# A change to a kernel

A Trainium2 kernel in raw Bass. Each change is traced through the code before it is run; then its result is given, and at the end why.

## The inputs

From the reference program:

~~~python
D_MODEL = 1024
BATCH = 1
SEQ = 256
DEPTH = 2
HEAD_DIM = 64
EPS = 1e-6
DA_HEADS = 4
DA_QK = HEAD_DIM
DA_V = 2 * HEAD_DIM
DA_WIDTH = DA_HEADS * DA_V
Q_BLOCK = 128
ROPE_THETA = 500000.0
ROT_DIM = HEAD_DIM // 4
SC_WIDTH = 256
SC_GROUPS = 4
CONV_W = 3
GLA_HEADS = 4
GLA_DK = 32
GLA_DV = 64
GLA_KW = GLA_HEADS * GLA_DK
GLA_VW = GLA_HEADS * GLA_DV
GLA_GATE_RANK = 16
GLA_GATE_TEMP = 16.0
GLA_CHUNK = 64
MIX_WIDTH = DA_WIDTH + SC_WIDTH + GLA_VW
IN_SIZES = (DA_HEADS * 2 * DA_QK, DA_HEADS * 2 * DA_QK, DA_WIDTH,
            SC_WIDTH, SC_WIDTH, SC_WIDTH,
            GLA_KW, GLA_KW, GLA_VW, GLA_VW, GLA_GATE_RANK)
IN_WIDTH = 3088
PEER_HEADS = 8
PEER_NKEYS = 128
PEER_EXPERTS = PEER_NKEYS * PEER_NKEYS
PEER_HALF = 128
PEER_QDIM = 2 * PEER_HALF
PEER_TOPK = 16
PEER_TOKEN_BLOCK = 128
N_MIXERS = 2
N_ATTN_LAYERS = (DEPTH + 1) // 2
N_RET_LAYERS = DEPTH // 2
NORM_EPS = 1e-6
N_NORMS = 6
D_FF = 2816
DILATED_GROUPS = ((128, 1), (512, 4), (2048, 16))
H_A = 16
def setup_inputs(seed=0):
    out = dict(first_inputs(seed))
    for name, value in second_inputs(seed + 1).items():
        if name != "x":
            out[name + "_2"] = value
    return out
def setup_inputs(seed=0):
    import zlib
    import numpy as np
    out = dict(_drawn_inputs(seed))
    spreads = {}
    factors = {'gla_norm': 3.687, 'norm_ffn': 3.923}
    for name, (base, spread) in spreads.items():
        noise = np.random.default_rng([zlib.crc32(name.encode()), seed]).standard_normal(out[name].shape)
        drawn = base * np.exp(spread * noise) if base else spread * noise
        out[name] = __import__('jax').numpy.asarray(drawn.astype(out[name].dtype))
    for name, factor in factors.items():
        out[name] = (out[name] * factor).astype(out[name].dtype)
    return out
~~~

## The kernel

This version passes the check below. Parts that the changes do not touch are left out, as marked.

~~~python
import concourse.bass as bass
from concourse import mybir
from concourse.alu_op_type import AluOpType as ALU
from contextlib import ExitStack, contextmanager
import math
import numpy as np
f32 = mybir.dt.float32
u32 = mybir.dt.uint32
i32 = mybir.dt.int32
ACT = mybir.ActivationFunctionType
AX = mybir.AxisListType.X
P = 128
SEQ = 256
NT = SEQ // P
D = 1024
KD = D // P
DEPTH = 2
EPS = 1e-6
QH = 4
QK = 64
COL_Q, COL_K, COL_V, COL_B, COL_C, COL_H, COL_GQ, COL_GK, COL_GV, COL_GR, COL_LR = (
    0, 512, 1024, 1536, 1792, 2048, 2304, 2432, 2560, 2816, 3072)
IN_W = 3088
RANK = IN_W - COL_LR
ROT = 8
CHUNK = 64
NCH = SEQ // CHUNK
SUB = CHUNK // 2
GH, GDK, GDV = 4, 32, 64
PH = 8
# ... lines 31 to 37 stand in the diff
FP = 256
NPIECE = FF // FP
NG = 3
AH = 16
ADH = 64
DIL = (1, 4, 16)
RADIUS = 64
NEG = -1e30
NBUCKET = 32
RH = 4
RV = 2048
CH = 512
SLOT = KD * CH
C_ID, C_MASK, C_SEL, C_BD, C_IOTA, C_INV = 0, 128, 384, 388, 644, 660
C_N = 668
R_COS, R_SIN, R_RELF, R_MF, R_RELB, R_MB = 0, 256, 512, 1024, 1536, 2048
R_N = 2560
TOEPW = 576
ROWW = NG * TOEPW
RES = 4
STEPS = SEQ // RES
NBLOCK = 13
WINDOW = 12
PAIRS = AH // 2
COUPLES = PAIRS * NT
KEYS = 2 * SEQ
def constants():
    c = np.zeros((P, C_N), np.float32)
    c[:, C_ID:C_ID + P] = np.eye(P)
    q, k = np.arange(P)[:, None], np.arange(P)[None]
    c[:, C_MASK + P:C_MASK + 2 * P] = np.where(k <= q, 0.0, NEG)
    c[:, C_SEL:C_SEL + GH] = (q // GDK == np.arange(GH)[None]) * np.float32(GDK ** -0.5)
    c[:, C_BD:C_BD + SEQ] = (q // GDK == np.arange(GH * GDV)[None] // GDV)
    c[:, C_IOTA:C_IOTA + TOPK] = np.arange(TOPK)
    c[:, C_INV:C_INV + ROT] = np.float32(500000.0) ** (-np.arange(0, 2 * ROT, 2, dtype=np.float32) / np.float32(2 * ROT))
    r = np.zeros((P, R_N), np.float32)
    inv = (1.0 / (10000.0 ** np.linspace(0.0, 1.0, P, dtype=np.float32))).astype(np.float32)
    ang = inv[:, None] * np.arange(SEQ, dtype=np.float32)[None]
    r[:, R_COS:R_COS + SEQ] = np.cos(ang)
    r[:, R_SIN:R_SIN + SEQ] = np.sin(ang)
    for jt in range(NT):
        rel = np.arange(SEQ)[None] - (jt * P + np.arange(P)[:, None])
        s = slice(jt * SEQ, (jt + 1) * SEQ)
        r[:, R_RELF:R_MF][:, s] = np.maximum(rel, 0)
        r[:, R_MF:R_RELB][:, s] = rel >= 0
        r[:, R_RELB:R_MB][:, s] = np.maximum(-rel, 0)
        r[:, R_MB:R_N][:, s] = rel <= 0
    oh = np.zeros((NBUCKET + 1, ROWW), np.float32)
    groups = [0] * 7 + [1] * 3 + [2] * 3
    ahead = [3 - n for n in range(7)] + 2 * [1 - n for n in range(3)]
    for n in range(NBLOCK):
        dil = DIL[groups[n]]
        rel = RES * (STEPS - 1 - np.arange(2 * STEPS - 1)) + ahead[n]
        half, exact = NBUCKET // 2, NBUCKET // 4
        m = np.abs(rel)
        large = exact + (np.log(np.maximum(m, 1) / exact) / np.log(1024 / exact) * (half - exact)).astype(np.int64)
        large = np.minimum(large, half - 1)
        b = (rel > 0) * half + np.where(m < exact, m, large)
        b = np.where((rel % dil == 0) & (m <= RADIUS * dil), b, NBUCKET)
        oh[b, n * P + np.arange(2 * STEPS - 1)] = 1.0
    return {"tables": c, "ret_tables": r, "bucket_onehot": oh}
class Tally:
    def __init__(self, n=0):
        self.n, self.turns = n, []
    def at(self):
        v = self.n
        for reg, per in self.turns:
            v = reg * per + v
        return v
    def add(self, k=1):
        self.n += k
        return self.at()
    def one(self):
        self.n += 1
        return 1
@contextmanager
def turns(eng, trips, counted):
    with eng.Fori(0, trips) as i:
        before = {t: t.n for t in counted}
        for t, per in counted.items():
            t.turns.append((i, per))
        yield i
        for t, per in counted.items():
            assert t.n - before[t] == per, (t.n - before[t], per)
            t.turns.pop()
            t.n = before[t] + trips * per
PLAN = [("final", 0), ("swiglu", 0), ("dilated", 0), ("swiglu", 1), ("swiglu", 2), ("retention", 0), ("swiglu", 3)]
STAGES = DEPTH * NT
# ... lines 126 to 132 stand in the diff
    (EVEN, (1, 2, 3, 4, 6, 7, 8, 9), (0, 1, 1, 3, 6, 7, 9, 9), (1, 2, 3, 4, 5, 6, 7, 8), (0, 1, 1, 3, 6, 7, 8, 9),
     (1, 2, 4, 5, 6, 7, 8, 8), (0, 1, 3, 4, 6, 7, 8, 9), LATE),
    (EVEN, (0, 1, 3, 5, 7, 7, 8, 9), (0, 0, 3, 4, 4, 6, 7, 9), (1, 2, 3, 4, 5, 6, 7, 8), (1, 2, 4, 5, 6, 7, 9, 9),
     (1, 2, 3, 5, 5, 7, 8, 9), (1, 2, 3, 4, 5, 6, 7, 9), LATE),
    (EVEN, (0, 1, 3, 5, 6, 7, 9, 9), EVEN, EVEN, EVEN, EVEN, EVEN, EVEN))
RANKED = 4
def route_steps(u):
    i, h = divmod(u - 1, PH)
    return ROUTE_STEPS[(0, 1, 1, 2)[i]][h]
def in_u_row(n):
    return SHARED + RING_V <= n < SHARED + RING_V + RING
def u_turn(n):
    return STAGES * PICKS + n - SHARED - RING_V
def v_turn(n):
    return n if n < SHARED + RING_V else n - RING
# ... lines 148 to 154 stand in the diff
    "kdn": 42, "prod0": 42, "rope": 46, "prod1": 48, "lam": 50, "sc0": 63, "states": 64, "sc1": 66, "sm0": 67,
    "intra": 69, "sc2": 72, "inter": 74, "sm1": 75, "sc3": 80, "gstats": 82, "convz": 83, "sm2": 84, "conv": 86,
    "sm3": 89, "stats": 96, "stats2": 97, "o0a": 104, "o1a": 104, "sum2": 104, "normed2": 107, "hT2": 109,
    "tokens": 19, "final": 20, "pre": 24, "early": 28, "mul0": 50, "mul1": 61, "mul2": 74, "mul3": 87}
ACT_AT = {
    "hT": 26, "gate": 33, "p4b": 34, "exps": 36, "trg": 37, "p0b": 46, "decay0": 40, "decay1": 43, "kdn": 48,
    "p1b": 47, "trq": 56, "p5b": 58, "trk": 59, "lam": 60, "sc0": 66, "wts": 66, "sc1": 69, "av0": 71, "p2b": 73,
    "sc2": 75, "pv0": 76, "av1": 79, "p3b": 81, "sc3": 83, "pv1": 84, "trG": 85, "trc": 87, "av2": 88, "pv2": 89,
    "av3": 93, "pv3": 96, "stats": 96, "trO": 100, "hT2": 111, "q0b": 117, "qt0": 118, "qs0": 122, "q1b": 123,
    "qt1": 128, "q2b": 129, "qs1": 131, "qt2": 134, "q3b": 136, "qs2": 137, "qt3": 138, "qs3": 140,
    "tokens": 20, "columns": 35, "silu0": 48, "silu1": 59, "turn0": 63, "silu2": 72, "turn1": 76, "silu3": 85, "turn2": 88, "turn3": 96}
PE_AT = {
    "hT": 26, "tail": 28, "p4a": 30, "gate": 32, "p4b": 32, "trg": 36, "p0a": 37, "p0b": 39, "p1a": 42, "kdn": 47,
    "p1b": 45, "c0": 49, "p5a": 53, "trq": 56, "p5b": 57, "trk": 59, "c1": 60, "sc0": 65, "states": 65, "p2a": 66,
    "sc1": 68, "intra": 69, "av0": 71, "p2b": 72, "sc2": 74, "inter": 75, "pv0": 75, "p3a": 76, "av1": 79, "p3b": 80,
    "sc3": 82, "pv1": 83, "trG": 86, "trc": 87, "av2": 88, "pv2": 89, "o0b": 90, "av3": 93, "o1b": 93, "pv3": 96,
    "trO": 100, "o0a": 102, "o1a": 105, "hT2": 111, "q0a": 113, "q0b": 116, "qt0": 118, "q1a": 119, "qs0": 122,
    "q1b": 122, "q2a": 125, "qt1": 127, "q2b": 128, "qs1": 131, "q3a": 131, "qt2": 134, "q3b": 135, "qs2": 137,
    "qt3": 138, "qs3": 140,
    "columns": 33, "gate0a": 40, "gate0b": 45, "gate1a": 51, "gate1b": 56, "turn0": 61, "gate2a": 64, "gate2b": 69, "turn1": 74,
    "gate3a": 77, "gate3b": 82, "turn2": 87, "turn3": 94}
POOL_AT = {
    "sum": 26, "diff0": 41, "diff1": 44, "inter": 80, "stats": 100, "sum2": 111,
    "final": 22, "pre": 26}
BASE = [-PE_AT["qs0"] - 2, -6] + [PICKS * (i - 1) for i in range(2, STAGES + 1)]
FOR_ACT = ["hT0", "hT1", "p4", "gT", "p0", "p1", "kdT", "qT", "p5", "kT", "a0", "p2", "o0", "a1", "p3", "o1", "ogT", "cT",
           "a2", "o2", "a3", "o3", "oT", "xT0", "xT1", "q0", "t0", "s0", "q1", "t1", "q2", "s1", "t2", "q3", "s2", "t3", "s3"]
OPENING = ["hT0", "hT1", "p4", "gT", "p0", "p1", "qT", "kT", "p2", "kdT", "a0", "o0", "a1", "p5", "o1", "a2", "a3", "o2", "o3",
           "p3", "oT", "cT", "ogT", "xT0", "xT1", "q0", "t0", "s0", "q0b", "t0b", "s0b", "q1", "t1", "q2", "s1", "t2", "q3",
           "s2", "t3", "s3"]
OPENING_BANKS = (4, 2, 6, 3)
OPENING_ORDER = (4, 0, 1, 2, 5, 3)
def act_ring_bank(n):
    return OPENING_BANKS[n % len(OPENING_BANKS)] if n < len(OPENING) else 4 + 2 * (n % 2)
def map_bank(i, h):
    return 7 if i == 0 and h % 2 else 2 * (i % NT)
class Strewn:
    def __init__(self, stage, early, at):
        self.slots = (BASE[i] + at[name] for i in range(STAGES + 1) for name in (stage(i) if i < STAGES else early()))
        self.at = next(self.slots)
    def upto(self, slot):
        while self.at is not None and self.at <= slot:
            self.at = next(self.slots, None)
def program(nc, a, out, scratch, plan):
    ctx = ExitStack()
    with ctx:
        def sb(name, shape, dt=f32):
            return ctx.enter_context(nc.sbuf_tensor(name, shape, dt))
        def sem(name):
            return ctx.enter_context(nc.semaphore(name))
        x = sb("x", [P, NT, D])
        xn = sb("xn", [P, NT, D])
        hT = sb("hT", [P, KD, SEQ])
        grow = sb("grow", [P, 2, D])
        tab = sb("tab", [P, C_N])
        ident = tab[:, C_ID:C_ID + P]
        mask2 = tab[:, C_MASK:C_MASK + SEQ]
        ones = sb("ones", [P, CHUNK])
        mhalf = sb("mhalf", [P, 16])
        st = sb("st", [P, 64])
        junk = sb("junk", [P, D])
        ARENA = 42528
        arena = sb("arena", [P, ARENA])
        pos = [0]
        def part(*shape, at=None):
            if at is not None:
                pos[0] = at
            n = math.prod(shape)
            v = arena[:, pos[0]:pos[0] + n]
            pos[0] += n
            assert pos[0] <= ARENA, pos
            if len(shape) == 1:
                return v
            names = "abcde"[:len(shape)]
            return v.rearrange(f"p ({' '.join(names)}) -> p {' '.join(names)}", **dict(zip(names, shape)))
        w = part(2, SLOT, at=0)
        wh = part(NHALF, HALF, at=0)
        wd = part(3, 2, D, at=2 * SLOT)
        M = part(SUB_BLOCKS, SUB, SUB, at=2 * SLOT)
        assert pos[0] == 2 * SLOT + 4 * D
        def mixer_parts(flat):
            maps = flat[:, 0:4 * SEQ].rearrange("p (a m s) -> p a m s", a=2, m=2)
            heads = flat[:, 5 * SEQ:7 * SEQ].rearrange("p (h n) -> p h n", h=QH)
            return maps, flat[:, 4 * SEQ:5 * SEQ], heads, flat[:, 7 * SEQ:8 * SEQ].rearrange("p (h e) -> p h e", h=GH)
        later_parts = mixer_parts(arena[:, 2 * SLOT:2 * SLOT + 8 * SEQ])
        common = pos[0]
        lamrow = part(DEPTH, 4, QK)
        gainrow = part(DEPTH, P)
        glarow = part(DEPTH, GDV)
        convw = part(DEPTH, 2, 3)
        gatew = part(DEPTH, P)
        gateb = part(DEPTH)
        keyn = part(DEPTH, 2, P)
        wtail = part(DEPTH, KD, RANK)
        keyT = part(2, P)
        trig = part(6, NT, ROT)
        posf = part(NT)
        posi = part(NT).bitcast(i32)
        kint = part(NT, ROT).bitcast(i32)
        lrT = part(P)
        urow = part(RING, D)
        vrow = part(RING_V, D)
        bias_rows = vrow[:, 0:2, :].rearrange("p a n -> p (a n)")
        onehot = vrow[:, 2:4, :].rearrange("p a n -> p (a n)")
        buckets = urow[:, 2, 0:NG * AH]
        opening_parts = mixer_parts(urow[:, 0:2, :].rearrange("p a n -> p (a n)"))
        def v_place(n):
            return urow[:, u_turn(n) % RING, :] if in_u_row(n) else vrow[:, v_turn(n) % RING_V, :]
        kept_place = [arena[:, NHALF * HALF:2 * SLOT]]
        score = part(PH, 2, NKEY)
        rs2 = part(2, NKEY)
        rv = part(2, TOPK)
        rif = part(2, TOPK)
        cand = part(TOPK, TOPK)
        cand2 = part(TOPK * TOPK)
        csc = part(4, TOPK)
        caf = part(2, TOPK)
        oh = part(2, TOPK, TOPK)
        ef = part(2, TOPK)
        eidf = part(TOPK)
        hdot = part(4, TOPK)
        gel = part(4, TOPK)
        gex = part(4, TOPK)
        wgt = part(4, TOPK)
        rsm = part(4, 4)
        ri = part(2, TOPK).bitcast(u32)
        ci = part(TOPK).bitcast(u32)
        cab = part(2, TOPK).bitcast(u32)
        eid = part(4, TOPK).bitcast(u32)
        natural = pos[0]
        proj = part(5 * CH)
        vk = part(NT, CH)
        gT = part(2, P)
        qT = part(2, QH, P)
        kT = part(QH, SEQ)
# ... lines 290 to 295 stand in the diff
        qsel = part(P, GH)
        atT = part(GH, CHUNK)
        kdn = part(P)
        rt = proj[:, 2 * CH:2 * CH + 4 * 16 * ROT].rearrange("p (a b e) -> p a b e", a=4, b=16)
        extra = part(EARLY - 2, SLOT, at=natural)
        hiddenT = part(EARLY, 2, SEQ)
        gated = part(2, FP)
        aN = part(2, SEQ, at=natural)
        aT = part(SEQ)
        cy = part(P)
        qn = part(CH, at=natural + 2 * CH)
        pq = part(4, P)
        hflat = hT[:, :, :].rearrange("p k s -> p (k s)")
        h1 = hflat[:, 0:KD * P].rearrange("p (k s) -> p k s", k=KD)
        diag = hflat[:, KD * P:KD * P + DIAGS * P].rearrange("p (d q) -> p d q", d=DIAGS)
        mid = junk[:, P:2 * P].rearrange("p (a c i) -> p a c i", a=2, c=2)
        qmid = junk[:, CH:CH + SUB * 2 * GH].rearrange("p (i h) -> p i h", h=GH)
        ptmp = part(2, CH, at=common)
        second = pos[0]
        ffh = part(2, 2, SEQ, at=second + D)
        products = part(4, KD // 2, 2, P)
        rowsums = part(4, KD // 2, P)
        tokens = part(2, 2 * NT, 2 * P)
        copies = part(2, 2, 2, 2 * P)
        shared = part(2 * P)
        hidden_sums = part(2, P)
        wd_rest = part(NPIECE - 3, 2, D)
        qk2 = part(2, 3 * KD, SEQ, at=second)
        qT2, kT2 = qk2[:, 0], qk2[:, 1]
        v2 = part(NT, NG * D)
        bias = part(4, WINDOW * STEPS)
        ssc = part(2, KEYS)
        pT2 = part(2, KEYS)
        oT = part(KD, SEQ)
        side_cols = part(4 * 3 * KD // 2 * ADH)
        four_cols = part(4, 2, KD // 2, P, at=SLOT + 5 * KD * P)
        assert pos[0] == second
        own_shared = part(2 * P, at=ARENA - 2 * P)
        wqk = arena[:, SLOT:SLOT + 2 * KD * P].rearrange("p (m k n) -> p m k n", m=2, k=KD)
        wv = arena[:, SLOT + 2 * KD * P:SLOT + 5 * KD * P].rearrange("p (g k n) -> p g k n", g=NG, k=KD)
        rtab = part(R_N, at=second)
        rq = part(KD, SEQ)
        rk = part(KD, SEQ)
        rvals = part(2, NT, CH)
        rgates = part(2, 2, NT, CH)
        dlg = part(8, 2 * RH)
        bns = part(4, 6)
        mv = part(4, 2)
        dec = part(RH, 4, SEQ)
        rp = part(2, 4, SEQ)
        rotating = pos[0]
        rtmp = part(4, RH, SEQ)
        rtk = part(4, RH, SEQ)
        yT = part(2 * KD, SEQ, at=rotating)
        rn = part(2, 4, CH)
        assert pos[0] == rotating + 2 * 4 * RH * SEQ
        part_copies = part(2, 2, 2 * P)
        part_shared = part(2 * P)
        part_cols = part(4, KD // 2, 2 * P, at=2 * SLOT)
        xnflat = xn[:, :, :].rearrange("p t n -> p (t n)")
        row_blocks = xnflat.rearrange("p (i k s) -> p i k s", i=4, k=KD // 2)
        junk4 = junk[:, :].rearrange("p (a b n) -> p a b n", a=2, b=2)
        part_rows = xnflat.rearrange("p (i k s) -> p i k s", i=4, k=KD // 2)
        cells = sb("cells", [P, 4])
        pb = ctx.enter_context(nc.psum_tensor("pb", [P, 8, CH], f32))
        pflat = pb[:, :, :].rearrange("p b n -> p (b n)")
        filled = [sem("bank_filled_for_act"), sem("bank_filled_for_dve")]
        took = [sem("bank_taken_by_act"), sem("bank_taken_by_dve")]
        w_ready = [sem("weights_ready_0"), sem("weights_ready_1")]
        third_ready = sem("weights_in_third_place_ready")
        w_free = [sem("weights_free_0"), sem("weights_free_1")]
        wd_ready = [sem(f"down_weights_ready_{s}") for s in range(3)]
        wd_free = [sem(f"down_weights_free_{s}") for s in range(3)]
        near_ready, far_ready = sem("near_column_differences_ready"), sem("far_column_differences_ready")
        rows_combined = sem("token_combinations_ready")
        first_summed, pair_summed, piece_summed = sem("first_products_summed"), sem("pair_summed"), sem("piece_summed")
        first_copied, pair_copied = sem("first_products_copied"), sem("pair_copied")
        shared_summed, shared_copied = sem("shared_sum_summed"), sem("shared_sum_copied")
        tokens_added, silu_ready = sem("token_rows_added"), sem("silu_ready")
        down_ready = [sem(f"down_weights_of_piece_{j}_ready") for j in range(NPIECE)]
# ... lines 376 to 393 left out
        kept_ready_w = [sem(f"kept_weights_ready_{n}") for n in range(len(KEPT))]
        kept_free = [sem(f"kept_weights_free_{n}") for n in range(len(KEPT))]
# ... lines 396 to 409 left out
        u_ready = [sem(f"u_row_ready_{r}") for r in range(RING)]
        v_ready = [sem(f"v_row_ready_{r}") for r in range(RING_V)]
        tokens_banked = sem("tokens_banked")
        v_added = sem("v_rows_added")
        u_used, v_used, diag_ready = sem("u_rows_used"), sem("v_rows_used"), sem("diagonals_ready")
# ... lines 415 to 445 left out
        for l in range(DEPTH):
# ... lines 447 to 451 left out
            for n, name in enumerate(("lam_q1", "lam_k1", "lam_q2", "lam_k2")):
                params[l].append((a[name][l].partition_broadcast(P), lamrow[:, l, n, :]))
# ... lines 454 to 459 left out
        for l in range(DEPTH):
            for b in range(2):
                params[l].append((a["conv_w"][l][:, b * P:(b + 1) * P].rearrange("j p -> p j"), convw[:, l, b, :]))
# ... lines 463 to 510 left out
        def _(pe):
# ... lines 512 to 572 left out
            def tile_summed(ins):
                ins.then_inc(pe_dve, sums.one())
                mark.setdefault("sums", []).append(sums.n)
# ... lines 576 to 604 left out
            def natural_to_hT(src):
                banks = []
                for c in range(KD // 2):
                    pe.wait_ge(took[c % 2], given[c % 2].add(1))
                    banks.append(ring(c % 2))
# ... lines 610 to 650 left out
            def half_chunk(o, part, first=0, between=None, kept=None):
# ... lines 652 to 658 left out
                else:
                    n, L, last = kept
                    pe.wait_ge(kept_ready_w[n], 16 * (L + 1))
                    wk = kept_place[n].rearrange("p (k n) -> p k n", n=CH)
# ... lines 663 to 711 left out
            def stage(i):
# ... lines 713 to 715 left out
                def kept_half(matrix, c, part):
                    piece = (matrix, c, part)
                    return (KEPT.index(piece), L, t == NT - 1) if piece in KEPT else None
# ... lines 719 to 1127 left out
            def weighted_row(n):
# ... lines 1129 to 1133 left out
                if in_u_row(n):
                    pe.wait_ge(u_ready[u_turn(n) % RING], 16 * (u_turn(n) // RING + 1))
                else:
                    pe.wait_ge(v_ready[v_turn(n) % RING_V], 16 * (v_turn(n) // RING_V + 1))
                for half in range(1 if n >= SHARED else 2):
                    ins = nc.tensor.matmul(pb[:, 2 * t + half, :], diag[:, n % DIAGS, :],
                                           v_place(n)[:, half * CH:(half + 1) * CH],
                                           start=n % PICKS == 0, stop=(n + 1) % PICKS == 0 or half == 1 and n + 1 == SHARED)
                ins.then_inc(v_used, 1)
# ... lines 1143 to 1195 left out
            def first_block():
                mixers = Strewn(stage, early, PE_AT)
                mixers.upto(-1)
                for n in range(STAGES * PICKS + LAG_SUM):
                    if n >= LAG_SUM:
                        weighted_row(n - LAG_SUM)
                    mixers.upto(n)
            summed_pieces, stages_mixed = [0], [0]
            def swiglu():
# ... lines 1205 to 1221 left out
                def opening(j, between=None):
                    s = used[j] = next_slot()
                    n = filledw[s].add(32)
                    mark.setdefault("pieces", []).append((s, n))
# ... lines 1226 to 1351 left out
                def by_tile():
# ... lines 1353 to 1359 left out
                    mark["tile1"].append(given[0].n)
# ... lines 1361 to 1389 left out
            def dilated():
# ... lines 1391 to 1402 left out
                def group(kind, pair):
# ... lines 1404 to 1409 left out
                    before = 4 * sum((g[0] == "four") == (kind == "four") for g in groups)
# ... lines 1411 to 1432 left out
                    groups.append((kind, pair, given[0].n, given[1].n, filledw[slot].n))
                    if c == 0:
                        pe.wait_ge(row_blocks_ready, 2)
                    pe.wait_ge(ready, before + 2)
# ... lines 1437 to 1440 left out
                    pe.wait_ge(ready, before + 4)
# ... lines 1442 to 1448 left out
                def projections(step, pair):
# ... lines 1450 to 1452 left out
                    elif step == 1:
                        pe.wait_ge(w_ready[1], filledw[1].add(80))
                        group("near", pair)
                        marks.append((given[0].n, given[1].n))
                    elif not sevenfold(pair):
                        values(step - 2)
                        if step == 3:
                            spent[0] = 1
                            marks.append((given[0].n, given[1].n))
                    elif step == 2:
                        group("values", pair)
                        marks.append((given[0].n, given[1].n))
# ... lines 1465 to 1502 left out
                for v in range(COUPLES):
                    for i in range(2):
                        pe.wait_ge(dve_pe, from_dve.add(1))
                        transpose_into(0, [ssc[:, i, j * P:(j + 1) * P] for j in range(4)])
                        turned.append(given[0].n)
# ... lines 1508 to 1514 left out
            def retention():
                values, heads = [], []
                def seven_products(turned=False):
# ... lines 1518 to 1543 left out
                    chunks.append((s, filledw[s].n, given[0].n, given[1].n))
# ... lines 1545 to 1563 left out
                values.append((given[0].n, given[1].n))
                for n in range(4):
                    seven_products(turned=True)
                    mark.setdefault("keys_queries", []).append((given[0].n, given[1].n))
# ... lines 1568 to 1592 left out
                def turned(h):
# ... lines 1594 to 1597 left out
                    heads.append((given[0].n, given[1].n))
                for h in range(RH):
                    if h:
                        seven_products()
                        values.append((given[0].n, given[1].n))
# ... lines 1603 to 1631 left out
        def _(dve):
# ... lines 1633 to 1761 left out
            def stage(i):
# ... lines 1763 to 1960 left out
                def opening():
# ... lines 1962 to 1996 left out
                    for c in range(2):
# ... lines 1998 to 2000 left out
                        mark.setdefault("opening_rows", []).append(got.at() + 2)
# ... lines 2002 to 2091 left out
            def added(i):
                t = i % NT
                dve.wait_ge(v_used, (i + 1) * PICKS)
# ... lines 2095 to 2099 left out
            def route(u):
# ... lines 2101 to 2104 left out
                if u >= 4:
                    dve.wait_ge(v_used, (u - 3) * TOPK)
# ... lines 2107 to 2165 left out
            def dot(n):
                row = urow[:, n % RING, :]
                dve.wait_ge(u_ready[n % RING], 16 * (n // RING + 1))
# ... lines 2169 to 2202 left out
            def early():
# ... lines 2204 to 2208 left out
                rows.append(gains_row())
# ... lines 2210 to 2212 left out
                rows.append(gains_row())
# ... lines 2214 to 2217 left out
            def first_block():
# ... lines 2219 to 2241 left out
                for n in range(SHARED, STAGES * PICKS):
                    if in_u_row(n):
                        dve.wait_ge(u_ready[u_turn(n) % RING], 16 * (u_turn(n) // RING + 1))
                    else:
                        dve.wait_ge(v_ready[v_turn(n) % RING_V], 16 * (v_turn(n) // RING_V + 1))
                    if n > SHARED:
                        dve.wait_ge(v_added, n - SHARED)
                    V.scalar_tensor_tensor(out=x[:, NT - 1, CH:D], in0=v_place(n)[:, CH:D],
                                           scalar=wgt[:, (heads - 1) % 4, n % TOPK:n % TOPK + 1], in1=x[:, NT - 1, CH:D],
                                           op0=ALU.mult, op1=ALU.add).then_inc(v_added, 1)
                dve.wait_ge(v_added, TOPK)
# ... lines 2253 to 2416 left out
            def dilated():
# ... lines 2418 to 2454 left out
                def group_sums(kind, pair):
# ... lines 2456 to 2471 left out
                    mark.setdefault("group_pairs_added", []).append(sums_added.n)
# ... lines 2473 to 2548 left out
            def retention():
# ... lines 2550 to 2580 left out
                def add_pairs(c, dst):
# ... lines 2582 to 2592 left out
                    mark.setdefault("pairs_added", []).append(added.n)
# ... lines 2594 to 2615 left out
                for h in range(RH):
                    if h:
                        dsts.append(rvals[:, h % 2].rearrange("p t (a n) -> p (t a) n", a=2))
                    for d in range(2):
                        dsts.append(rgates[:, h % 2, d].rearrange("p t (a n) -> p (t a) n", a=2))
# ... lines 2621 to 2766 left out
        def _(act):
# ... lines 2768 to 3073 left out
            def diagonal(n):
                u, k = divmod(n, TOPK)
                act.wait_ge(wgt_ready, u + 1)
                if n >= DIAGS:
                    act.wait_ge(v_used, n - DIAGS + 1)
# ... lines 3079 to 3103 left out
            def first_block():
# ... lines 3105 to 3108 left out
                for n in range(STAGES * PICKS):
# ... lines 3110 to 3112 left out
                    if n >= LAG_DIAG:
                        diagonal(n - LAG_DIAG)
# ... lines 3115 to 3118 left out
                for n in range(STAGES * PICKS - LAG_DIAG, STAGES * PICKS):
# ... lines 3120 to 3361 left out
        def _(pool):
# ... lines 3363 to 3367 left out
                n = rows[0]
                rows[0] += 1
                if n < n_norms and not still_there(n):
                    pool.dma_start(grow[:, n % 2, :], gains[n].partition_broadcast(P)).then_inc(grow_ready[n % 2], 16)
            def root(dst, src, n):
                G.tensor_tensor(dst, src, mhalf[:, 0:n], ALU.pow).then_inc(pool_dve, 1)
            used = Tally()
            def next_gains():
                pool.wait_ge(gains_used, used.add(1))
                load_gains()
            def norms_by_tile(last=False):
                for t in range(NT):
                    pool.wait_ge(dve_pool, from_dve.add(1))
                    root(st[:, 4 + t:5 + t], st[:, 2 + t:3 + t], 1)
                    if not last:
                        pool.wait_ge(dve_pool, from_dve.add(1))
                        root(st[:, 14 + t:15 + t], st[:, 6 + t:7 + t], 1)
                if not last:
                    load_gains()
                    next_gains()
            def stage(i):
                def rooted(dst, src, n):
                    pool.wait_ge(dve_pool, from_dve.add(1))
                    root(dst, src, n)
                def causal(c):
                    pool.wait_ge(dve_pool, from_dve.add(1))
                    m = slice(2 * c, 2 * c + 2)
                    G.affine_select(out=M[:, m], in_=M[:, m], compare_op=ALU.is_ge, fill=masked, base=0,
                                    pattern=[[0, 2], [1, SUB], [-1, SUB]], channel_multiplier=0).then_inc(pool_act, 1)
                if i == 0:
                    rooted(st[:, 4:5], st[:, 2:3], 1)
                    load_gains()
                    causal(0)
                    causal(1)
                    rooted(st[:, 40:44], st[:, 40:44], 4)
                    rooted(st[:, 48:52], st[:, 48:52], 4)
                    pool.wait_ge(bias_taken, 4)
                    pool.dma_start(scratch[:, 0:NBLOCK * P], bias_rows[0:AH, 0:NBLOCK * P]).then_inc(toep_stored, 16)
                    rooted(st[:, 60:61], st[:, 59:60], 1)
                    load_gains()
                    return
                yield "sum"
                rooted(st[:, 4:5], st[:, 2:3], 1)
                load_gains()
                for c in range(2):
                    yield f"diff{c}"
                    causal(c)
                yield "inter"
                rooted(st[:, 48:52], st[:, 48:52], 4)
                yield "stats"
                rooted(st[:, 40:44], st[:, 40:44], 4)
                yield "sum2"
                rooted(st[:, 4:5], st[:, 2:3], 1)
                load_gains()
            def early():
                yield "final"
                pool.wait_ge(dve_pool, from_dve.add(1))
                root(st[:, 4:5], st[:, 2:3], 1)
                load_gains()
                yield "pre"
                pool.wait_ge(dve_pool, from_dve.add(1))
                root(st[:, 4:5], st[:, 2:3], 1)
            table_u = a["peer_u"].rearrange("l e d -> (l e) d")
            table_v = a["peer_v"].rearrange("l e d -> (l e) d")
            def gather_u(n):
                u, k = divmod(n, TOPK)
                if k == 0:
                    pool.wait_ge(eid_ready, u + 1)
                if n >= RING:
                    pool.wait_ge(u_used, n - RING + 1)
                G.indirect_dma_start(
                    out=urow[:, n % RING, :], out_offset=None, in_=table_u,
                    in_offset=bass.IndirectOffsetOnAxis(ap=eid[:, u % 4, k:k + 1], axis=0)
                ).then_inc(u_ready[n % RING], 16)
            def gather_v(n):
                u, k = divmod(n, TOPK)
                if n == 0:
                    pool.wait_ge(toep_stored, 16)
                if in_u_row(n):
                    pool.wait_ge(u_used, u_turn(n) - RING + 1)
# ... lines 3448 to 3457 stand in the diff
                    in_offset=bass.IndirectOffsetOnAxis(ap=eid[:, u % 4, k:k + 1], axis=0)
                ).then_inc(ready, 16)
            def first_block():
                mixers = Strewn(stage, early, POOL_AT)
                mixers.upto(-1)
                for n in range(STAGES * PICKS):
                    gather_u(n)
                    if n >= LAG_V:
                        gather_v(n - LAG_V)
                    mixers.upto(n)
                for n in range(STAGES * PICKS - LAG_V, STAGES * PICKS):
                    gather_v(n)
            def dilated():
                def side_differences(kind, pair):
                    c = next(c for c, g in enumerate(mark["groups"]) if g[0:2] == (kind, pair))
                    q, cols = (near_quarter, near_cols) if kind == "near" else (value_quarter, value_cols)
                    sides = [g for g in mark["groups"][0:c] if g[0] != "four"]
                    pool.wait_ge(w_ready[1], mark["groups"][c][4])
                    if sides:
                        pool.wait_ge(filled[1], sides[-1][3])
                    n = 4 * len(sides)
                    G.tensor_tensor(cols[:, 0], q(0, 1), q(0, 0), ALU.subtract).then_inc(side_ready, 1)
                    G.tensor_tensor(cols[:, 1], q(1, 1), q(0, 1), ALU.subtract).then_inc(side_ready, 1)
                    pool.wait_ge(side_ready, n + 1)
                    G.tensor_tensor(cols[:, 2], q(1, 1), cols[:, 0], ALU.subtract).then_inc(side_ready, 1)
                    pool.wait_ge(side_ready, n + 3)
                    G.tensor_tensor(cols[:, 3], q(1, 0), cols[:, 2], ALU.subtract).then_inc(side_ready, 1)
                for pair in range(PAIRS):
                    side_differences("near", pair)
                    if sevenfold(pair):
                        side_differences("values", pair)
                norms_by_tile()
            def retention():
                pool.dma_start(rtab[:], a["ret_tables"]).then_inc(rtab_ready, 16)
                pool.dma_start(dlg[:, 0, :], a["ret_decay_logit_2"].rearrange("o d h -> (o d h)").partition_broadcast(P)
                               ).then_inc(rtab_ready, 16)
                for h in range(RH):
                    pool.wait_ge(dve_pool, from_dve.add(1))
                    root(st[:, 8:12], st[:, 2:6], 4)
                norms_by_tile()
            masked = pool.to_reg(NEG)
            G.memset(mhalf[:], -0.5).then_inc(pool_set, 3)
            pool.wait_ge(pool_set, 3)
            load_gains()
            pool.wait_ge(tab_ready, 16)
            first_block()
            for name, L in plan:
                if name == "final":
                    for _ in range(2):
                        pool.wait_ge(dve_pool, from_dve.add(1))
                        root(st[:, 5:6], st[:, 3:4], 1)
                    load_gains()
                    next_gains()
                elif name == "swiglu":
                    norms_by_tile(last=(name, L) == PLAN[-1])
                elif name == "dilated":
                    dilated()
                else:
                    retention()
        @block.sync
        def _(sp):
            slot, fills, downs = [0], [Tally(), Tally()], [Tally(), Tally(), Tally()]
            def fill(parts):
                s = slot[0]
                slot[0] ^= 1
                n = fills[s].add(1)
                if not isinstance(n, int) or n > 1:
                    sp.wait_ge(w_free[s], n)
                for off, n, src in parts:
                    dst = w[:, s, off:off + n].rearrange("p (k n) -> p k n", k=src.shape[1])
                    sp.dma_start(dst, src).then_inc(w_ready[s], 16)
            def chunk(mat, col, row=0):
                v = mat[row:row + D, :].rearrange("(k p) n -> p k n", p=P)
                return [(0, KD * CH, v[:, :, bass.ds(col, CH)] if not isinstance(col, int) else v[:, :, col:col + CH])]
            def fill_third(place, mat, col, row=0):
                for off, n, src in chunk(mat, col, row):
                    sp.dma_start(place.rearrange("p (k n) -> p k n", k=KD), src).then_inc(third_ready, 16)
            halves = [0]
            def wide_half(mat, piece):
                n, s = halves[0], halves[0] % NHALF
# ... lines 3538 to 3541 left out
            def half(mat, c, part, piece, i):
                src = mat[part * (D // 2):(part + 1) * (D // 2), c * CH:(c + 1) * CH].rearrange("(k p) n -> p k n", p=P)
                if piece in KEPT:
                    k = KEPT.index(piece)
# ... lines 3546 to 3549 left out
                    sp.dma_start(kept_place[k].rearrange("p (k n) -> p k n", n=CH), src).then_inc(kept_ready_w[k], 16)
# ... lines 3551 to 3560 left out
            def first_block():
# ... lines 3562 to 3579 left out
                for k in range(len(KEPT)):
# ... lines 3581 to 3693 left out
~~~

## The check

Each version is built for the chip and then run in the instruction-level simulator with its race detector on. The run must end, and the outputs must be finite and agree with the reference within bounds. A version can fail by a data race, a semaphore race, a deadlock, NaN or inf, wrong values, a read of memory that it has not written, or a refusal by the build. The simulator fills memory that was never written with NaN and refuses most reads of bytes that still belong to an earlier tile.

## Change 1, to the kernel above

~~~diff
--- before.py
+++ after.py
@@ -31,7 +31,7 @@
 NKEY = 128
 TOPK = 16
 RING = 6
-RING_V = 6
+RING_V = 4
 EARLY = 4
 DIAGS = 8
 FF = 2816
@@ -126,7 +126,7 @@
 BANKED = 26
 PICKS = PH * TOPK
 SHARED = STAGES * PICKS - TOPK
-LAG_V, LAG_DIAG, LAG_SUM = 17, 16, 19
+LAG_V, LAG_DIAG, LAG_SUM = 19, 16, 19
 EVEN = (2, 3, 4, 5, 6, 7, 8, 9)
 LATE = (7, 7, 8, 8, 9, 9, 10, 10)
 ROUTE_STEPS = (
@@ -148,7 +148,7 @@
 HALF = KD // 2 * CH
 NHALF = 3
 IN_ORDER = (4, 0, 1, 5, 2, 3)
-KEPT = (("q", 3, 1), ("q", 3, 0),)
+KEPT = (("q", 3, 1), ("q", 3, 0), ("q", 2, 1))
 SUB_BLOCKS = CHUNK * NT // SUB
 DVE_AT = {
     "xupd": 18, "sum": 20, "normed": 22, "tail": 27, "gate": 30, "scan": 33, "diff0": 34, "diff1": 37, "glaq": 40,
@@ -290,6 +290,7 @@
         bT = part(2, P)
         zc = part(2, P + 2)
         stt = part(NCH, SEQ)
+        kept_place.append(part(HALF))
         kept_place.append(part(HALF))
         sgr = part(GH, GDV)
         zg, lg, cb, eb, qb, kd = (part(P) for _ in range(6))
@@ -3448,10 +3449,11 @@
                     ready = u_ready[u_turn(n) % RING]
                 else:
                     m = v_turn(n)
-                    if m >= RING_V:
-                        pool.wait_ge(v_used, m - RING_V + 1)
-                    if m - RING_V >= SHARED:
-                        pool.wait_ge(v_added, m - RING_V - SHARED + 1)
+                    before = m - RING_V + (RING if m >= SHARED + 2 * RING_V else 0)
+                    if before >= 0:
+                        pool.wait_ge(v_used, before + 1)
+                    if before >= SHARED:
+                        pool.wait_ge(v_added, before - SHARED + 1)
                     ready = v_ready[m % RING_V]
                 G.indirect_dma_start(
                     out=v_place(n), out_offset=None, in_=table_v,
~~~

### Trace

1. The diff in order.
   - `RING_V` 6 → 4: `vrow`, the `v_ready` list, `in_u_row`, `u_turn`, `v_turn`, and every arena offset after `vrow`.
   - `LAG_V` 17 → 19: where Pool issues `gather_v`.
   - `KEPT` gains `("q", 2, 1)`: a third `kept_ready_w` and `kept_free`, and a weight half kept between the tiles of a layer.
   - One more `kept_place.append(part(HALF))` after `stt`.
   - `gather_v` computes `before`, the previous pick in the same row, and waits on `v_used` and `v_added` with it.

2. Constants. STAGES = 4, PICKS = 128 and SHARED = 496, so picks run 0..511. `in_u_row` is now 500..505. `u_turn(500) = 512` and `u_turn(505) = 517`. `v_turn(n)` is n below 500; picks 506..511 become turns 500..505.

3. Does `before` name the true last occupant?
   - n = 3: m = 3, before = -1, no ring wait, row unused.
   - n = 4: before = 0, `v_used` ≥ 1.
   - n = 250: before = 246, `v_used` ≥ 247, row 2; pick 246 is also in row 2.
   - n = 499: before = 495, `v_used` ≥ 496.
   - n = 506: m = 500, row 0, before = 496; waits `v_used` ≥ 497 and `v_added` ≥ 1.
   - n = 509: m = 503, before = 499; waits `v_used` ≥ 500 and `v_added` ≥ 4.
   - n = 510: m = 504 = SHARED + 2·RING_V, before = 504 - 4 + 6 = 506. Turn 500 was indeed pick 506. Waits `v_used` ≥ 507 and `v_added` ≥ 11.
   - n = 511: before = 507; waits 508 and 12.
   PE increments `v_used` once per pick in order, and DVE reaches `v_added` = n - 495 after pick n. Both readers are covered. The old formula would have named 500 for n = 510; the new term corrects exactly that.

4. Picks in u rows. n = 500 goes to `urow` 512 % 6 = 2 and waits `u_used` ≥ 507, so dot 506, the row's last reader, is done. n = 505 waits 512. In row 2, picks 2, 8, ..., 506 make 85 fills; the readers wait 16·(512//6 + 1) = 16·86. That count matches.

5. Ready counts in v rows. Turn 500 is fill 126 of row 0, and PE and DVE wait 16·126. The next fill of that row, turn 504, is issued only after both readers of 506. Thus one DMA is in flight per `v_ready` semaphore, and the full multiple of 16 means landed data, as the Trainium skill's DMA page requires.

6. Can the shorter ring deadlock? At Pool step n, `gather_v(n-19)` waits for `weighted_row(n-23)`. Before, it was n - 17 - 6 = n - 23. The backward wait is unchanged. The forward one tightens: PE step n needs Pool step n, formerly n - 2. Pool step n needs `gather_u(n)`, which waits for dot n - 6, and the Pool mixer parts up to slot n - 1.

7. So a cycle would need DVE at slot d to wait for PE at slot e > d + 6, or a Pool part at p < e waiting on such a DVE part. Named pairs: `sc0` 63/65, `sc1` 66/68, `intra` 69/69, `sc2` 72/74, `inter` 74/75, `sc3` 80/82, `o1a` 104/105, `hT2` 109/111. The largest lead is 2. The late route: route 16 has steps starting at 7, assuming its row ends in `LATE`, so slot 247, against `qs0` at 128 + 122 = 250. PE step 250 needs `gather_u(250)`, hence dot 244, already done. The lead of 3 is inside the margin of 6.

8. Pool parts against DVE: `sum` 26/20, `diff0` 41/34, `diff1` 44/37, `inter` 80/74, `stats` 100/96, `sum2` 111/104. For `sum2`, DVE at 104 can wait for PE `o1a` at 105. That needs Pool step 105, which precedes 111. For `stats`, PE `pv3` at 96 needs Pool step 96, before 100. `added(0)` at slot 146 needs `weighted_row(127)`, PE step 146, Pool step 146, dot 140. No cycle appears.

9. Does an `eid_ready` boundary close one? `gather_u(192)` needs route 12, whose printed steps end by about slot 186. DVE `sc0` at 191 waits PE 193, later than that. For the tail, DVE adds 496..499 before Pool needs `v_added` 1..4, and 506 and 507 need rows already issued. The DVE lines just before that tail loop are left out.

10. `eid` lifetime: two picks more of lag. `route(u)` waits `v_used` ≥ (u-3)·16, so every v gather of head u - 4 has landed and been used before `eid[:, u % 4]` is rewritten. The lag cannot break this.

11. Opening data in `vrow`. `bias_rows` is rows 0:2 and `onehot` rows 2:4, so four rows suffice. ROWW = 1728 ≤ 2048. `gather_v(0)` still waits `toep_stored` ≥ 16, which follows the product that consumed `onehot`.

12. Arena sum, in fp32 words. common = 8192 + 4096 = 12288. Parameters to `lrT` take 2434, so `urow` starts at 14722 and `vrow` at 20866. `vrow` ends at 24962 (was 27010). Routing parts take 3952, giving natural = 28914 (was 30962). Then `proj` to `kT` 5888, `bT` 256, `zc` 260, `stt` 1024: offset 7428. Kept places span 7428..9476 and 9476..11524. The rest is `sgr` 256, six times 128 = 768, `qsel` 512, `atT` 256, `kdn` 128, ending at 28914 + 13444 = 42358. That is 169432 bytes of 170112, the same end as before.

13. Are overlays over the third kept place safe? Relative to natural, `extra` is 0..8192, `hiddenT` 8192..10240, `gated` 10240..10752. `hiddenT` and `gated` now lie over kept places 1 and 2. The last read of place 2 is the PE product q2b of stage 3, BASE 256 + 128 = slot 384. The early gate products start at 384 + 40 on the same in-order engine, and `hiddenT` can only be made from them. The load of place 2 was complete before q2b. So the overwrite is ordered by data flow. `extra` stops before 9476.

14. Absolute positions moved under later overlays. `wd_rest` is 26112..42496 and crossed `extra` and `hiddenT` before too; the pieces it meets shift by one. Its loading lines are left out. `own_shared`, 42272..42528, meets both `wd_rest` and the same `kdn` words as before.

15. Third kept half: `half` tests `piece in KEPT`, PE tests the same tuple, and semaphores are made by `range(len(KEPT))`. PE waits `kept_ready_w[n]` ≥ 16·(L+1). `kept_place` has three entries for three pieces. The SP loop `for k in range(len(KEPT))` also scales, though its body is left out. Semaphores: two fewer `v_ready`, two more kept, net zero.

16. Weighing: the riskiest new access is the gather of pick 510 into row 0, over pick 506. It is closed by `before = m - RING_V + (RING if m >= SHARED + 2 * RING_V else 0)` with both waits. What remains is unseen code around the moved overlays and the ring of halves. No printed line shows a fault, so the forecast is that the version passes.

Verdict before the run: it passes the check (chance of passing: 83 in 100).

### Result

The version passed the check. It also gave the right result on a Trainium2 chip.

## Why change 1 passed

A near version failed with a data race:

~~~text
RaceCondition: Single-core race (core 0)
WRITE(arena) without proper synchronization with prior op WRITE(arena) that updates v_row_ready_0 to 2016, but this WRITE only waited on v_row_ready_0 >= 2000. Both are SDMA packets (numbered per (queue, engine) ring, over the whole run, in the order their producers registered them): prior is packets on SWDGE queue 0 (qPoolDynamic) engines 0,1,2,3,4,5,6,7,8,9,10,11,12,13,14,15 (#1025 on engine 0); current is packets on SWDGE queue 0 (qPoolDynamic) engines 0,1,2,3,4,5,6,7,8,9,10,11,12,13,14,15 (#1029 on engine 0): same ring (engine 0), but no packet from #1025 up to (not including) #1029 carrie [cut]
[cut]
~~~

From that version to this one:

~~~diff
--- before.py
+++ after.py
@@ -3450,8 +3450,9 @@
                 else:
                     m = v_turn(n)
-                    if m >= RING_V:
-                        pool.wait_ge(v_used, m - RING_V + 1)
-                    if m - RING_V >= SHARED:
-                        pool.wait_ge(v_added, m - RING_V - SHARED + 1)
+                    before = m - RING_V + (RING if m >= SHARED + 2 * RING_V else 0)
+                    if before >= 0:
+                        pool.wait_ge(v_used, before + 1)
+                    if before >= SHARED:
+                        pool.wait_ge(v_added, before - SHARED + 1)
                     ready = v_ready[m % RING_V]
                 G.indirect_dma_start(
~~~

The easiest place to break is the tail of the v ring. With `RING_V = 4`, picks 500..505 go to u rows and picks 506..511 become turns 500..505. Pick 510 is turn 504, in row 0, and that row's last occupant is turn 500, which is pick 506. Turn and pick numbers differ by 6 there. `before = m - RING_V + (RING if m >= SHARED + 2 * RING_V else 0)` gives 506, so Pool waits `v_used` ≥ 507 and `v_added` ≥ 11. PE and DVE reach those counts only after waiting for pick 506's full ready count.

The near version kept `m - RING_V`. For turn 504 it waited `v_used` ≥ 501 and `v_added` ≥ 5, the readers of pick 500, which lies in a u row. Its message fits exactly: 2016 = 16·126 is the completion of turn 500 in row 0, and the write had been ordered only after 2000 = 16·125. The pair is therefore the gathers of picks 506 and 510, both SWDGE writes to the same bytes. Sharing a ring does not order them: the Trainium skill's page on DMA bandwidth and descriptors says two DMAs through one engine need a completion wait. The rule that decides comes from that page and the message; the mapping comes from the code.

The trace in hindsight. The forecast was right. Step 3 decided it: it ran n = 506, 509, 510 and 511, found 506 as the true occupant before 510, and stated that the old formula named 500. Step 5 supplied fill 126, which is the 2016 of the near version's message. Step 7's list is incomplete: it leaves out `gate`, at 30 in `DVE_AT` and 32 in `PE_AT`, so its largest lead of 2 is shown only for the pairs it names. That lead of 2 is also inside the margin of 6. Steps 7, 8 and 9 paired slot names across engines without the stage bodies, so their deadlock margins rested partly on inference. Steps 14 and 15 rested on left-out loading lines for `wd_rest` and the kept halves. The pass settles those doubts for the simulator, and the right chip result agrees for the run made.

To carry over. When a ring's depth changes and some late items are diverted elsewhere, map each item back to the item that last filled its slot, and check that every reader's counter is awaited in that item's numbering, above all on the second lap after the diversion.
